# A change to a kernel

A Trainium2 kernel in raw Bass for eight cores. Each change is traced through the code before it is run; then its result is given, and at the end why.

## The inputs

From the reference program:

~~~python
D_MODEL = 1024
BATCH = 1
SEQ = 1024
DEPTH = 1
MIX_WIDTH = D_MODEL
GLA_WIDTH = MIX_WIDTH // 2
GLA_HEADS = 4
GLA_DV = GLA_WIDTH // GLA_HEADS
GLA_DK = GLA_DV // 2
GLA_GATE_RANK = 16
GLA_GATE_NORMALIZER = 16.0
GLA_CHUNK = 64
SB_WIDTH = MIX_WIDTH - GLA_WIDTH
SB_HEAD_DIM = 64
SB_HEADS = SB_WIDTH // SB_HEAD_DIM
SB_BLOCK = 128
MEM_LEN = 256
MEM_HEADS = 4
MEM_HEAD_DIM = D_MODEL // MEM_HEADS
D_FF = -(-8 * D_MODEL // (3 * 256)) * 256
RMS_EPS = 1e-6
GLA_QK_W = GLA_HEADS * GLA_DK
GLA_V_W = GLA_HEADS * GLA_DV
IN_SIZES = (GLA_QK_W, GLA_QK_W, GLA_V_W, GLA_V_W, GLA_GATE_RANK, SB_WIDTH, SB_WIDTH, SB_WIDTH)
D_IN = sum(IN_SIZES)
kernel_name = "hybrid_gla_stickbreaking_memxattn_swiglu"
_drawn_inputs = setup_inputs
def setup_inputs(seed: int = 0) -> dict:
    key = jax.random.key(seed)
    ks = jax.random.split(key, 24)
    f32 = jnp.float32
    def w(k, shape, fan_in):
        return jax.random.normal(k, (DEPTH,) + shape, f32) * (fan_in ** -0.5)
    def gain(k, n):
        return 1.0 + 0.01 * jax.random.normal(k, (DEPTH, n), f32)
    return {
        "x": jax.random.normal(ks[0], (BATCH, SEQ, D_MODEL), f32),
        "mem": jax.random.normal(ks[1], (BATCH, MEM_LEN, D_MODEL), f32),
        "mix_norm_w": gain(ks[2], D_MODEL),
        "w_in": w(ks[3], (D_MODEL, D_IN), D_MODEL),
        "w_gk_up": w(ks[4], (GLA_GATE_RANK, GLA_QK_W), GLA_GATE_RANK),
        "b_gk": 0.1 * jax.random.normal(ks[5], (DEPTH, GLA_QK_W), f32),
        "gla_norm_w": gain(ks[6], GLA_DV),
        "sb_norm_w": gain(ks[7], SB_HEAD_DIM),
        "w_out": w(ks[8], (MIX_WIDTH, D_MODEL), MIX_WIDTH),
        "xattn_norm_w": gain(ks[9], D_MODEL),
        "mem_norm_w": gain(ks[10], D_MODEL),
        "w_mq": w(ks[11], (D_MODEL, D_MODEL), D_MODEL),
        "w_mkv": w(ks[12], (D_MODEL, 2 * D_MODEL), D_MODEL),
        "mq_norm_w": gain(ks[13], MEM_HEAD_DIM),
        "mk_norm_w": gain(ks[14], MEM_HEAD_DIM),
        "w_mo": w(ks[15], (D_MODEL, D_MODEL), D_MODEL),
        "ffn_norm_w": gain(ks[16], D_MODEL),
        "w_gate_up": w(ks[17], (D_MODEL, 2 * D_FF), D_MODEL),
        "w_down": w(ks[18], (D_FF, D_MODEL), D_FF),
    }
def setup_inputs(seed=0):
    import zlib
    import numpy as np
    out = dict(_drawn_inputs(seed))
    spreads = {}
    factors = {'mix_norm_w': 4.708,
     'b_gk': 3.433,
     'gla_norm_w': 8.0,
     'sb_norm_w': 8.0,
     'xattn_norm_w': 8.0,
     'mem_norm_w': 8.0,
     'mq_norm_w': 8.0,
     'mk_norm_w': 8.0,
     'ffn_norm_w': 8.0}
    for name, (base, spread) in spreads.items():
        noise = np.random.default_rng([zlib.crc32(name.encode()), seed]).standard_normal(out[name].shape)
        drawn = base * np.exp(spread * noise) if base else spread * noise
        out[name] = __import__('jax').numpy.asarray(drawn.astype(out[name].dtype))
    for name, factor in factors.items():
        out[name] = (out[name] * factor).astype(out[name].dtype)
    return out
~~~

## The kernel

This version passes the check below. Parts that the changes do not touch are left out, as marked.

~~~python
from contextlib import ExitStack
import concourse.bass as bass
from concourse import mybir
ACT = mybir.ActivationFunctionType
ALU = mybir.AluOpType
AX = mybir.AxisListType
F32 = mybir.dt.float32
F32R = mybir.dt.float32r
BF16 = mybir.dt.bfloat16
CORES = 8
P = 128
SEQ = 1024
D = 1024
KT = D // P
TT = SEQ // P
HALF = 512
# ... lines 17 to 19 left out
GH, GDK, GDV, RANK = 4, 64, 128, 16
SUB = 32
NSUB = P // SUB
GCLAMP = 38.0 * 16.0
MASKED = -1.0e30
SBH, SBD = 8, 64
UNITS = 2 * SBH
CHUNK = 256
NCH = DFF // CHUNK
PRIOR = SEQ - P
# ... lines 30 to 36 stand in the diff
    if _c >= 2:
        PANELS.append((f"dn{_c - 2}", 2))
PANELS += [(f"dn{NCH - 2}", 2), (f"dn{NCH - 1}", 2)]
def piece_table():
    first, n = {}, 0
    for name, count in PANELS:
        first[name] = n
        n += count
    return first, n
FIRST, PIECES = piece_table()
COUNT = dict(PANELS)
def piece_of(name, j):
    if name in ("gu0", "gu1"):
        return FIRST["gu0"] + j // 2 * 4 + (name == "gu1") * 2 + j % 2
    return FIRST[name] + j
def slots(n, extensions):
    free = [(-1, s) for s in range(n)]
    for after, more in extensions:
        free += [(after, n + m) for m in range(more)]
        n += more
    out = []
    for p in range(PIECES):
        before, s = min(free)
        free.remove((before, s))
        out.append((s, before))
        free.append((p, s))
    return out
EXT = [(FIRST["ks"] + 3, 2, 1), (FIRST["wo0"], 4, 2), (FIRST["mo0"], 6, 4)]
RAW_AT = [0 + 4 * s for s in range(9)] + [120, 124] + [68 + 4 * s for s in range(4)] + [148 + 4 * s for s in range(6)]
HI_AT = [36 + 4 * s for s in range(8)] + [128] + [84, 88] + [96 + 4 * s for s in range(4)]
RAW_SLOT = slots(9, [(a, r) for a, r, _ in EXT])
HI_SLOT = slots(8, [(a, h) for a, _, h in EXT])
def split_engines():
    hi, lo = [], []
    for name, count in PANELS:
        for j in range(count):
            p = len(hi)
            if name in ("gu0", "gu1"):
                hi.append("act")
                lo.append("pool" if p - FIRST["gu0"] in (2, 4, 6) else "dve")
            elif name[:2] in ("gu", "dn"):
                c = p % 6
                hi.append("dve" if c == 5 else "act")
                lo.append("pool" if c in (1, 4) else "dve")
            else:
                hi.append("dve" if name == "mv0" or name in ("vs", "mq1", "mv1") and j >= 2 else "act")
                lo.append("dve" if name == "mv1" and j >= 2 else "pool" if p % 2 or name in ("mk1", "mv0", "wo0") else "dve")
    return hi, lo
HI_ON, LO_ON = split_engines()
# ... lines 86 to 99 stand in the diff
    if _g == 2:
        GROUPS.append(("S", 1))
    if _g == 4:
        GROUPS += [("ga0", 5), ("ga1", 6)]
    if _g == 5:
        GROUPS += [("go0", 7), ("go1", 4)]
GROUPS += [(f"z{u}", (2, 0, 1)[u % 3]) for u in range(UNITS)] + [(f"aT{u}", 3 + u % 2) for u in range(UNITS)] + [("o", 5)]
GROUPS += [(f"mem{g}", 6 + g % 2) for g in range(6)]
GROUPS += [("mixT0", 0), ("mixT1", 1), ("wo0", 2), ("wo1", 3), ("x2T0", 0), ("kh0", 6), ("kh1", 7), ("kh2", 4), ("kh3", 5),
           ("x2T1", 1), ("mq0", 2), ("mq1", 3), ("qT0", 6), ("mem6", 4), ("qT1", 7), ("sc0", 0), ("sc1", 1), ("mem7", 5),
           ("pT0", 2), ("pT1", 3), ("ov0", 6), ("ov1", 7), ("mo0", 2), ("mo1", 3), ("x3T0", 0), ("x3T1", 1)]
GROUPS += [(f"gu{c}", 4 + c % 3) for c in range(NCH)] + [(f"hT{c}", c % 2) for c in range(NCH)] + [("dn0", 2), ("dn1", 3)]
def bank_table():
    table, had = {}, [0] * 8
    for name, bank in GROUPS:
        table[name] = (bank, had[bank])
        had[bank] += 1
    return table
BANK = bank_table()
# ... lines 119 to 125 stand in the diff
            n += 1
            count[p] = n
    return group, count
USED_GROUP, USED_COUNT = last_uses()
class Steps:
    def __init__(self, eng, sem):
        self.eng, self.sem, self.done = eng, sem, 0
# ... lines 133 to 138 left out
def build(nc, io):
    with ExitStack() as ctx:
# ... lines 141 to 149 left out
        xhi = at("xhi", X, [P, KT, SEQ], F32R)
        xraw = at("xraw", X + 32, [P, KT, SEQ])
        xlo = at("xlo", X + 32, [P, KT, SEQ], F32R)
        XN = 132
        xn = [at(f"xn{s}", XN + 4 * s, [P, D]) for s in range(4)]
        xthi = [at(f"xthi{s}", XN + 8 + 4 * s, [P, D], F32R) for s in range(2)]
        xtlo = [at(f"xtlo{s}", XN + 4 * s, [P, D], F32R) for s in range(2)]
        ks = at("ks", XN, [P, 4, SEQ])
        kslo = at("kslo", XN, [P, 4, SEQ], F32R)
        kshi = at("kshi", X + 28, [P, 4, SEQ], F32R)
        G = 148
        kg = at("kg", G, [P, 2, SEQ])
        pre = at("pre", G + 8, [P, 2, SEQ])
        gt = at("gt", G + 16, [P, 2, SEQ])
        lrt = at("lrt", G + 16, [2 * RANK, SEQ])
        ktokhi = at("ktokhi", G + 8, [P, TT - 1, 256], F32R)
        ktoklo = at("ktoklo", G + 16, [P, TT - 1, 256], F32R)
# ... lines 167 to 178 left out
        V = 172
        vs = at("vs", V, [P, TT, 512])
# ... lines 181 to 184 left out
        diag = at("diag", V + 17.5, [P, TT, P])
# ... lines 186 to 190 left out
        qsThi = at("qsThi", 195, [P, 4, P], F32R)
        gout = at("gout", 190, [P, 512])
        vgo = at("vgo", 192, [P, 512])
        qgT = at("qgT", 194, [P, 2, P])
        qtok = at("qtok", 195, [P, 768])
        wgu2 = at("wgu2", 195, [2 * RANK, 256])
        state = at("state", 198, [P, 2, P])
        csum = at("csum", 199, [P, 2, P + 1])
        rb = at("rb", 200.125, [P, SEQ])
# ... lines 200 to 203 left out
        el = [at(f"el{i}", X + 2 * i, [P, HALF]) for i in range(3)]
        spl = [at(f"spl{i}", X + 6 + 2 * i, [P, HALF]) for i in range(2)]
        cs = [at(f"cs{i}", X + 10 + 2 * i, [P, HALF]) for i in range(2)]
        att = [at(f"att{i}", X + 14 + 2 * i, [P, HALF]) for i in range(3)]
# ... lines 208 to 216 left out
        C = 204.125
        ident = at("ident", C, [P, P])
        ones = at("ones", C + 0.5, [P, P])
# ... lines 220 to 224 left out
        ssq, lnv, rstd, rstd8 = small[:, 0:10], small[:, 10:20], small[:, 20:30], small[:, 30:31]
# ... lines 226 to 232 left out
        ps_all = ctx.enter_context(nc.psum_tensor("ps_all", [P, 8, HALF], F32))
        def bank(name):
            return ps_all[:, BANK[name][0], :]
# ... lines 236 to 241 left out
        wcols_landed, wgu_landed, mem_landed = sem("wcols_landed"), sem("wgu_landed"), sem("mem_landed")
# ... lines 243 to 245 left out
        xn_landed = [sem(f"xn_landed{s}") for s in range(4)]
        xn_squared, xn_used = sem("xn_squared"), sem("xn_used")
        ones_ready = sem("ones_ready")
        consts_ready, kgw_hi, kgw_lo, x_hi, x_lo = (sem(n) for n in ("consts_ready", "kgw_hi", "kgw_lo", "x_hi", "x_lo"))
        rstd_ready, diag_ready, log_ready, sums_ready = (sem(n) for n in ("rstd_ready", "diag_ready", "log_ready", "sums_ready"))
        lrt_ready, decay_ready, kdec_ready = sem("lrt_ready"), sem("decay_ready"), sem("kdec_ready")
        kt_hi, xt_hi, xt_lo, y_hi, y_lo = (sem(n) for n in ("kt_hi", "xt_hi", "xt_lo", "y_hi", "y_lo"))
        qs_hi, ks_hi, ks_lo, ks_lo_late = (sem(n) for n in ("qs_hi", "ks_hi", "ks_lo", "ks_lo_late"))
# ... lines 254 to 263 left out
        def wait_full(eng, name):
            b, n = BANK[name]
            eng.wait_ge(bank_full[b], n + 1)
# ... lines 267 to 269 left out
        def wait_bank(eng, name):
            b, n = BANK[name]
            if n:
                eng.wait_ge(bank_free[b], n)
        def full(name):
            return bank_full[BANK[name][0]]
        def freed(name):
            return bank_free[BANK[name][0]]
# ... lines 278 to 296 left out
        def column_parts(k):
            return [slice(0, HALF), slice(HALF, SEQ)] if k == 0 else [slice(0, SEQ)]
        block = ctx.enter_context(nc.Block())
        @block.sync
        def _(sp):
            def piece(p):
                s, before = RAW_SLOT[p]
                if before >= 0:
                    wait_used(sp, before)
                sp.dma_start(raw[s][:], io["weights"][p]).then_inc(raw_landed[s], 16)
            def pieces(a, b):
                for p in range(a, b):
                    piece(p)
            def tile(n, src):
                if n >= 4:
                    sp.wait_ge(xn_squared, n - 3)
                sp.dma_start(xn[n % 4][:], src).then_inc(xn_landed[n % 4], 16)
            def earlier_tile(t):
                if t < 2:
                    sp.wait_ge(xn_squared, TT + 1 + t)
                else:
                    sp.wait_ge(xn_used, t - 1)
                sp.dma_start(xn[t % 2][:], io["x_n"][t + 1]).then_inc(xn_landed[t % 2], 16)
            for k in range(KT):
                for n, c in enumerate(column_parts(k)):
                    sp.dma_start(xraw[:, k, c], io["x_t"][k][:, c]).then_inc(x_landed[k + KT * n], 16)
                    if k == 0 and n == 0:
                        sp.dma_start(wcols[:], io["wcols"]).then_inc(wcols_landed, 16)
                    if k % 2 == 0 and n == 0:
                        sp.dma_start(kgraw[:, k:k + 2, :], io["w_kg"][:, k:k + 2, :]).then_inc(kgw_landed[k // 2], 16)
# ... lines 327 to 336 stand in the diff
            for t in range(2):
                earlier_tile(t)
            pieces(FIRST["ks"], FIRST["ks"] + 4)
            for t in range(2, TT - 1):
                earlier_tile(t)
            pieces(FIRST["mk0"], FIRST["mk1"])
            wait_full(sp, "go1")
            sp.dma_start(mraw[:], io["mem_t"]).then_inc(mem_landed, 16)
            pieces(FIRST["mk1"], FIRST["mq0"])
            wait_full(sp, "o")
            sp.dma_start(xres[:], io["x_n"][0]).then_inc(xres_landed, 16)
            pieces(FIRST["mq0"], PIECES)
# ... lines 349 to 353 left out
        def _(pool):
            st = Steps(pool, pool_step)
            pool.memset(ones[:], 1.0).then_inc(ones_ready, 1)
# ... lines 357 to 367 left out
            pool.tensor_copy(negm_b[:], negm[:]).then_inc(consts_ready, 1)
            for p in range(PIECES):
                if p == FIRST["mv0"]:
                    for f in range(2, 4):
                        pool.wait_ge(ks_hi, f + 1)
                        pool.tensor_tensor(kslo[:, f, :], ks[:, f, :], kshi[:, f, :].bitcast(F32), ALU.subtract).then_inc(ks_lo_late, 1)
# ... lines 374 to 378 left out
        def _(pe):
# ... lines 380 to 386 left out
            def panel_k(name, k, per):
                p, w = piece_of(name, k // per), 1024 // per
                c = slice((k % per) * w, (k % per + 1) * w)
                return p, w_hi_of(p)[:, c], w_lo_of(p)[:, c]
            def token_group(name, group, dst, s_hi, s_lo, per=2, wait_k=None, last_use=True, ks_=range(KT)):
                for k in ks_:
# ... lines 393 to 400 left out
                    if k == KT - 1:
                        ins.then_inc(full(group), 1)
                    elif last_use and k % per == per - 1:
                        ins.then_inc(w_used, 1)
            def transposes(group, srcs, wait=True):
# ... lines 406 to 410 left out
                ins.then_inc(full(group), 1)
            pe.wait_ge(ones_ready, 1)
            for _ in range(WARM_UP):
                pe.matmul(bank("rb0")[:, 0:P], ones[:], ones[:], start=True, stop=True)
            def key_products(k, keys, m, first, last):
                for hf in range(2):
                    if first:
                        pe.wait_ge(x_hi, hf + 1)
                    for f in range(2):
                        c, fc, g = slice(hf * HALF, (hf + 1) * HALF), slice(f * P, (f + 1) * P), f"kg{f}{hf}"
                        ins = pe.matmul(bank(g), keys[:, k, fc], m[:, k, c], start=first, stop=last, skip_group_check=True)
                        if last:
                            ins.then_inc(full(g), 1)
            def gate_products(k, m, first, last):
                for hf in range(2):
                    c, g = slice(hf * HALF, (hf + 1) * HALF), f"gk{hf}"
                    ins = pe.matmul(bank(g)[0:2 * RANK, :], gkhl[:, k, :], m[:, k, c], start=first, stop=last, skip_group_check=True)
                    if last:
                        ins.then_inc(full(g), 1)
# ... lines 430 to 433 left out
                key_products(k, kghi, xhi, k == 0, False)
                pe.wait_ge(kgw_lo, k // 2 + 1)
                key_products(k, kglo, xhi, False, False)
                gate_products(k, xhi, k == 0, False)
                pe.wait_ge(x_lo, k + 1)
                key_products(k, kghi, xlo, False, k == KT - 1)
                gate_products(k, xlo, False, k == KT - 1)
# ... lines 441 to 469 stand in the diff
                    transposes("qgT", [qtok[:, 512 + j * P:512 + (j + 1) * P] for j in range(2)])
                if t == TT - 2:
                    pe.wait_ge(kdec_ready, 1)
# ... lines 473 to 478 stand in the diff
                for k in ks_:
                    p, s_hi, s_lo = panel_k("ks", k, 2)
                    if k == 0:
                        wait_bank(pe, f"ks{g}")
                    if g == 0 and k % 2 == 0:
                        split_ready(p)
                    c, fc = slice(hf * HALF, (hf + 1) * HALF), slice(f * P, (f + 1) * P)
                    ins = three(bank(f"ks{g}"), s_hi[:, fc], s_lo[:, fc], xhi[:, k, c], xlo[:, k, c], k == 0, k == KT - 1)
                    if g == 7 and k % 2 and k < KT - 1:
                        ins.then_inc(w_used, 1)
                    if k == KT - 1:
                        ins.then_inc(full(f"ks{g}"), 1)
            for t in range(TT - 1):
# ... lines 492 to 495 left out
                pe.wait_ge(xt_hi, t + 1)
                pe.wait_ge(xt_lo, t + 1)
                wait_evacuated(pe, f"kT{t // 2}")
                for k in range(KT):
# ... lines 500 to 502 left out
                    ins = three(bank(y)[:, (k % 2) * 256:(k % 2 + 1) * 256], xthi[t % 2][:, kc], xtlo[t % 2][:, kc], ktokhi[:, t, :],
                                ktoklo[:, t, :], t == 0 and k % 2 == 0, t == TT - 2)
                    if t == TT - 2 and k % 2:
                        ins.then_inc(full(y), 1)
                if t < TT - 2:
# ... lines 508 to 510 left out
            for k in range(KT):
# ... lines 512 to 514 left out
                p, m_hi, m_lo = panel_k("vg", k, 2)
# ... lines 516 to 518 left out
                if k == KT - 1:
                    ins.then_inc(full("S"), 1)
                elif k % 2:
                    ins.then_inc(w_used, 1)
            def gla_scores(a, b):
                for n in range(a, b):
# ... lines 525 to 532 left out
                    if n % (2 * NSUB) == 2 * NSUB - 1:
                        ins.then_inc(full(f"ga{r}"), 1)
            def gla_outputs():
# ... lines 536 to 538 left out
                wait_evacuated(pe, "vg")
                for r in range(2):
# ... lines 541 to 548 left out
                    ins.then_inc(full(g), 1)
# ... lines 550 to 557 left out
            def scores(u):
                h, hf = u // 2, u % 2
# ... lines 560 to 563 left out
                if u == 0:
                    wait_evacuated(pe, "qsT")
                wait_bank(pe, f"z{u}")
                rows, c = slice(64 * r, 64 * r + 64), slice(hf * HALF, (hf + 1) * HALF)
                ins = three(bank(f"z{u}"), qsThi[rows, pr, :], qsTlo[rows, pr, :], kshi[rows, pr, c], kslo[rows, pr, c], True, hf == 1)
                if hf == 0:
                    ins = pe.matmul(bank(f"z{u}")[:, 0:P], ident_b[:], negm_b[:], start=False, stop=True, skip_group_check=True)
                ins.then_inc(full(f"z{u}"), 1)
# ... lines 572 to 574 left out
            def values(u, tiles):
                h, hf = u // 2, u % 2
                for j in tiles:
                    if j == 0:
                        wait_evacuated(pe, f"aT{u}")
                        if u == 0:
                            wait_bank(pe, "o")
                            for t in range(6, TT):
                                wait_evacuated(pe, f"vs{t}")
                    ins = pe.matmul(bank("o")[:, h * SBD:(h + 1) * SBD], attT[u % 2][:, j, :], vs[:, 4 * hf + j, h * SBD:(h + 1) * SBD],
                                    start=u == 0 and j == 0, stop=hf == 1 and j == 3, skip_group_check=True)
                    if j == 3:
                        ins.then_inc(full("o") if u == UNITS - 1 else sb_av, 1)
# ... lines 588 to 647 left out
            for n in range(2):
# ... lines 649 to 656 left out
                ins.then_inc(full(f"sc{n}"), 1)
# ... lines 658 to 661 left out
            for n in range(2):
# ... lines 663 to 670 left out
                ins.then_inc(full(f"ov{n}"), 1)
# ... lines 672 to 676 left out
            def down(c):
# ... lines 678 to 680 left out
                for f, n in [(f, n) for n in range(2) for f in range(2)] if last else [(f, n) for f in range(2) for n in range(2)]:
                    p = piece_of(f"dn{c}", f)
# ... lines 683 to 685 left out
                    cc = slice(n * HALF, (n + 1) * HALF)
                    ins = three(bank(f"dn{n}"), hidhi[c % 2][:, f, :], hidlo[c % 2][:, f, :], w_hi_of(p)[:, cc], w_lo_of(p)[:, cc],
                                c == 0 and f == 0, last and f == 1)
                    if last and f == 1:
                        ins.then_inc(full(f"dn{n}"), 1)
# ... lines 691 to 705 left out
        def _(act):
            st = Steps(act, act_step)
            def high(name, first=0, count=None):
                for j in range(first, COUNT[name] if count is None else first + count):
                    p = piece_of(name, j)
                    if HI_ON[p] == "act":
                        landed(act, p)
                        may_write_hi(act, p)
                        act.activation(w_hi_of(p)[:], raw[RAW_SLOT[p][0]][:], ACT.Identity).then_inc(hi_made["act"], 1)
            def squares(a, b):
                for t in range(a, b):
                    act.wait_ge(xn_landed[t % 4], 16 * (t // 4 + 1))
                    act.activation(xn[t % 4][:], xn[t % 4][:], ACT.Square, accum_out=ssq[:, t:t + 1]).then_inc(xn_squared, 1)
            def inverse_root(dst, ln, src, scale, ready):
                st.mark(act.activation(ln, src, ACT.Ln, bias=EPS, scale=scale))
                st.settle()
                act.activation(dst, ln, ACT.Exp, scale=-0.5).then_inc(ready, 1)
            act.preload_act_table_set("natural_log_exp_and_others")
            act.wait_ge(wcols_landed, 16)
            for k in range(KT):
                for n, c in enumerate(column_parts(k)):
                    act.wait_ge(x_landed[k + KT * n], 16)
                    act.activation(xhi[:, k, c], xraw[:, k, c], ACT.Identity, scale=wcols[:, WC_MIX + k:WC_MIX + k + 1]).then_inc(x_hi, 1)
                    if k % 2 == 0 and n == 0:
# ... lines 730 to 764 stand in the diff
            st.mark(act.activation(gt[:], pre[:], ACT.Abs))
            st.settle()
# ... lines 767 to 793 stand in the diff
                act.activation(ktokhi[:, t, :], bank(f"kT{t // 2}")[:, (t % 2) * 256:(t % 2 + 1) * 256], ACT.Identity,
                               scale=rstd[:, t + 1:t + 2]).then_inc(kt_hi, 1)
            earlier_high(0)
            earlier_high(1)
            value_tile(6)
            value_tile(7)
            high("ks")
            wait_full(act, "vg")
            act.activation(vgo[:], bank("vg"), ACT.Identity, scale=rstd[:, 0:1]).then_inc(freed("vg"), 1)
            for t in range(2, TT - 1):
                earlier_high(t)
            for b in range(4):
                wait_evacuated(act, f"y{b}")
                act.activation(yhi[:, 2 * b:2 * b + 2, :], yraw[:, 2 * b:2 * b + 2, :], ACT.Identity).then_inc(y_hi, 1)
            act.wait_ge(gx_ready, 1)
            act.activation(kx[:], kx[:], ACT.Exp, scale=1.0 / 16)
            act.activation(qx[:], qx[:], ACT.Exp, scale=1.0 / 16).then_inc(ge_ready, 1)
            high("mk0")
# ... lines 812 to 818 left out
            for k in range(KT):
                act.activation(mhi[:, k, :], mraw[:, k, :], ACT.Identity, scale=wcols[:, WC_MEM + k:WC_MEM + k + 1]).then_inc(mem_hi, 1)
            def memory_out(g):
                wait_full(act, f"mem{g}")
                dst = (kraw if g < 4 else vmem)[:, g % 2, (g // 2 % 2) * HALF:(g // 2 % 2 + 1) * HALF]
                if g == 0:
                    wait_full(act, "go1")
                act.activation(dst, bank(f"mem{g}"), ACT.Identity, scale=rstd[:, TT + g % 2:TT + g % 2 + 1]).then_inc(freed(f"mem{g}"), 1)
# ... lines 827 to 830 left out
            for u in range(UNITS + 3):
# ... lines 832 to 838 left out
                if u < UNITS:
                    st.settle(absolute[u])
                    exped[u] = st.mark(act.activation(el[u % 3][:], el[u % 3][:], ACT.Exp, scale=-1.0))
# ... lines 842 to 846 left out
                if u in (0, 1, 2, 4):
                    high("mk1", (0, 1, 2, 4).index(u), 1)
                if 12 <= u < 16:
                    high("wo0", u - 12, 1)
# ... lines 851 to 857 left out
                if u == 18:
                    st.settle(last)
                    inverse_root(krs, kln, kss, 1.0 / 256, kr_ready)
                    high("wo1", 0, 1)
            def turned_high(which, n):
                buf = "a" if which in ("mix", "ov") else "b"
                wait_evacuated(act, turned_group(which, n))
                act.activation(hT[buf][0][:, 4 * n:4 * n + 4, :], hT32[buf][:, 4 * n:4 * n + 4, :], ACT.Identity).then_inc(hT_hi, 1)
# ... lines 866 to 872 left out
            high("wo1", 1)
            high("mq0")
            def sum_of_squares(n, sums, squared):
                act.activation(osq[:].rearrange("p h d -> p (h d)"), xres[:, n * HALF:(n + 1) * HALF], ACT.Square,
# ... lines 877 to 880 left out
            high("mq1", 0, 2)
# ... lines 882 to 887 left out
            high("mv1", 0, 2)
            for q in range(4):
                wait_full(act, f"kh{q}")
                act.wait_ge(kcomb_ready, 1)
                for k in range(2):
                    ins = act.activation(khat[:, 2 * q + k, :], bank(f"kh{q}")[:, k * MEM:(k + 1) * MEM], ACT.Identity, scale=kcomb[:, k:k + 1])
                ins.then_inc(freed(f"kh{q}"), 1)
# ... lines 895 to 900 left out
            for n in range(2):
                wait_full(act, f"qT{n}")
                act.activation(qT[:, 4 * n:4 * n + 4, :].rearrange("p k t -> p (k t)"), bank(f"qT{n}"), ACT.Copy).then_inc(freed(f"qT{n}"), 1)
            high("mo0", 0, 2)
            for n in range(2):
                act.wait_ge(nb_ready, n + 1)
                for h in range(2 * n, 2 * n + 2):
                    ins = act.activation(prob[:, h, :], bank(f"sc{n}")[:, (h % 2) * MEM:(h % 2 + 1) * MEM], ACT.Exp, bias=nb[:, h:h + 1],
                                         scale=rq[:, h:h + 1], accum_out=den[:, h:h + 1])
                    if h % 2:
                        ins.then_inc(freed(f"sc{n}"), 1)
            high("mo0", 2)
            for n in range(2):
# ... lines 914 to 917 left out
                act.activation(probt[:, 4 * n:4 * n + 4, :].rearrange("p k t -> p (k t)"), bank(f"pT{n}"), ACT.Copy).then_inc(freed(f"pT{n}"), 1)
            high("mo1", 0, 1)
            turned_high("ov", 0)
            turned_high("ov", 1)
            high("mo1", 1)
            high("gu0", 0, 2)
            high("gu1", 0, 2)
            high("gu0", 2)
# ... lines 926 to 929 left out
            high("gu1", 2)
# ... lines 931 to 936 left out
            high("gu2")
            act.wait_ge(r3_ready, 1)
            def gate(c):
# ... lines 940 to 942 left out
                act.activation(sgate[c % 2][:], bank(f"gu{c}")[:, 0:CHUNK], ACT.Silu, scale=r3).then_inc(f_gate, 1)
            def hidden_high(c):
                wait_full(act, f"hT{c}")
                if c >= 2:
                    wait_used(act, FIRST[f"dn{c - 2}"] + 1)
                act.activation(hidhi[c % 2][:].rearrange("p f t -> p (f t)"), bank(f"hT{c}")[:, 0:CHUNK], ACT.Identity).then_inc(f_hi, 1)
            for c in range(NCH + 1):
                if c < NCH:
                    gate(c)
                    if c == 0:
                        high("dn0")
                if c >= 1:
                    hidden_high(c - 1)
                if 0 < c < NCH:
                    high(f"dn{c}")
                if c + 3 < NCH:
                    high(f"gu{c + 3}")
        @block.vector
        def _(dve):
            st = Steps(dve, dve_step)
            def low(name, first=0, count=None):
                for j in range(first, COUNT[name] if count is None else first + count):
                    p = piece_of(name, j)
                    if HI_ON[p] == "dve":
                        landed(dve, p)
                        may_write_hi(dve, p)
                        dve.tensor_copy(w_hi_of(p)[:], raw[RAW_SLOT[p][0]][:]).then_inc(hi_made["dve"], 1)
                    if LO_ON[p] == "dve":
                        dve.wait_ge(hi_made[HI_ON[p]], HI_COUNT[p])
                        dve.tensor_tensor(w_lo_of(p)[:], raw[RAW_SLOT[p][0]][:], w_hi_of(p)[:].bitcast(F32),
                                          ALU.subtract).then_inc(lo_made["dve"], 1)
            dve.wait_ge(wcols_landed, 16)
            for k in range(KT):
                if k % 2 == 0:
                    dve.wait_ge(kgw_hi, k // 2 + 1)
                    dve.tensor_tensor(kglo[:, k:k + 2, 0:256], kgraw[:, k:k + 2, 0:256], kghi[:, k:k + 2, :].bitcast(F32), ALU.subtract)
                    dve.tensor_tensor(gkhl[:, k:k + 2, RANK:2 * RANK], kgraw[:, k:k + 2, 256:272], gkhl[:, k:k + 2, 0:RANK].bitcast(F32),
                                      ALU.subtract).then_inc(kgw_lo, 1)
# ... lines 981 to 993 stand in the diff
                wait_evacuated(dve, f"gk{hf}")
                dve.tensor_tensor(lrt[:, c], lrt[:, c], rb[0:2 * RANK, c], ALU.mult).then_inc(lrt_ready, 1)
            for f in range(2):
                for hf in range(2):
# ... lines 998 to 1005 stand in the diff
            st.settle()
            st.mark(dve.memset(gt[:, :, 0:1], 0.0))
            for f in range(2):
                dve.tensor_tensor_scan(out=csum[:, f, 1:P + 1], data0=pre[:, f, 0:P], data1=pre[:, f, 0:P], initial=0.0,
                                       op0=ALU.add, op1=ALU.bypass)
            for f in range(2):
# ... lines 1012 to 1025 stand in the diff
            wait_full(dve, "kT3")
            for t in range(TT - 1):
                g = f"kT{t // 2}"
                dve.wait_ge(kt_hi, min(t // 2 * 2 + 2, TT - 1))
                ins = dve.scalar_tensor_tensor(out=ktoklo[:, t, :], in0=bank(g)[:, (t % 2) * 256:(t % 2 + 1) * 256],
                                               scalar=rstd[:, t + 1:t + 2], in1=ktokhi[:, t, :].bitcast(F32), op0=ALU.mult, op1=ALU.subtract)
                if t % 2 or t == TT - 2:
                    ins.then_inc(freed(g), 1)
            earlier_low(0)
            earlier_low(1)
            low("ks")
            for t in range(2, TT - 1):
                earlier_low(t)
            def key_tile(g):
                f, c = g // 2, slice((g % 2) * HALF, (g % 2 + 1) * HALF)
                wait_full(dve, f"ks{g}")
                dve.tensor_tensor(ks[:, f, c], bank(f"ks{g}"), rb[:, c], ALU.mult).then_inc(freed(f"ks{g}"), 1)
            def scale_columns(dst, src, col, n, width):
                return dve.tensor_tensor(dst, src.rearrange("p (k c) -> p k c", k=n),
                                         wcols[:, col:col + n].unsqueeze(2).to_broadcast([P, n, width]), ALU.mult)
            for b in range(4):
# ... lines 1047 to 1050 left out
                scale_columns(yraw[:, 2 * b:2 * b + 2, :], bank(f"y{b}"), WC_MIX + 2 * b, 2, 256).then_inc(freed(f"y{b}"), 1)
# ... lines 1052 to 1062 left out
            ins.then_inc(freed("S"), 1)
# ... lines 1064 to 1075 left out
            dve.tensor_tensor(kx[:], kx[:], kg[:, :, 0:P].unsqueeze(2).to_broadcast([P, 2, NSUB, P]), ALU.mult)
            dve.tensor_tensor(qx[:, 0:2], qx[:, 0:2], qgT[:].unsqueeze(1).to_broadcast([P, 2, 2, P]), ALU.mult).then_inc(gm_ready, 1)
            key_tile(3)
            key_tile(4)
            low("mk0", 0, 2)
            for r in range(2):
                wait_full(dve, f"ga{r}")
                dve.tensor_tensor(at_sb[:, r], bank(f"ga{r}")[:, 0:2 * P].rearrange("p (a i) -> p a i", a=2),
                                  gmask[:].unsqueeze(1).to_broadcast([P, 2, P]), ALU.mult).then_inc(freed(f"ga{r}"), 1)
            low("mk0", 2)
            key_tile(5)
            dve.wait_ge(gr_ready, 1)
            for h in (0, 2, 1, 3):
                g = gout[:, h * GDV:(h + 1) * GDV]
                ins = dve.scalar_tensor_tensor(out=g, in0=bank(f"go{h % 2}")[:, h // 2 * GDV:(h // 2 + 1) * GDV], scalar=grs[:, h:h + 1],
                                               in1=g, op0=ALU.mult, op1=ALU.mult)
                if h == 2:
                    ins.then_inc(freed("go0"), 1)
            ins.then_inc(freed("go1"), 1)
            for k in range(KT):
                dve.wait_ge(mem_hi, k + 1)
                dve.scalar_tensor_tensor(out=mlo[:, k, :], in0=mraw[:, k, :], scalar=wcols[:, WC_MEM + k:WC_MEM + k + 1],
                                         in1=mhi[:, k, :].bitcast(F32), op0=ALU.mult, op1=ALU.subtract).then_inc(mem_lo, 1)
            st.mark(dve.tensor_tensor(kcomb, wcols[:, WC_MQ:WC_MQ + 2], wcols[:, WC_MK:WC_MK + 2], ALU.mult))
            st.settle()
            dve.tensor_scalar(kcomb, kcomb, 1.0 / 16, None, ALU.mult).then_inc(kcomb_ready, 1)
            key_tile(6)
            def keys_high(f):
                wait_full(dve, "ks7")
                wait_evacuated(dve, f"ks{2 * f}")
                wait_evacuated(dve, f"ks{2 * f + 1}")
                dve.tensor_copy(kshi[:, f, :], ks[:, f, :]).then_inc(ks_hi, 1)
            def keys_low(f):
                dve.wait_ge(ks_hi, f + 1)
                dve.tensor_tensor(kslo[:, f, :], ks[:, f, :], kshi[:, f, :].bitcast(F32), ALU.subtract).then_inc(ks_lo, 1)
# ... lines 1111 to 1114 left out
            def log_weight(u):
# ... lines 1116 to 1118 left out
                dve.tensor_tensor(att[u % 3][:], bank(f"z{u}"), cs[u % 2][:], ALU.subtract).then_inc(freed(f"z{u}"), 1)
            for u in range(UNITS + 3):
                if 1 <= u <= UNITS:
                    log_weight(u - 1)
                if u < UNITS:
# ... lines 1124 to 1128 left out
                    before = cs[(u - 1) % 2][:, HALF - 1:HALF] if u % 2 else 0.0
                    scanned[u] = st.mark(dve.tensor_tensor_scan(out=cs[u % 2][:], data0=spl[u % 2][:], data1=spl[u % 2][:], initial=before,
                                                                op0=ALU.add, op1=ALU.bypass))
                if 3 <= u:
# ... lines 1133 to 1135 left out
                    dve.tensor_copy(attT[(u - 3) % 2][:].rearrange("p j q -> p (j q)"), bank(f"aT{u - 3}")).then_inc(freed(f"aT{u - 3}"), 1)
# ... lines 1137 to 1143 left out
            def turned_scaled(which, n):
# ... lines 1145 to 1155 left out
                ins.then_inc(freed(g), 1)
# ... lines 1157 to 1167 left out
            dve.tensor_tensor(os_[:], bank("o").rearrange("p (h d) -> p h d", d=SBD), ors.unsqueeze(2).to_broadcast([P, SBH, SBD]),
                              ALU.mult).then_inc(freed("o"), 1)
# ... lines 1170 to 1178 left out
            def residual(group, n):
                wait_full(dve, group)
                c = slice(n * HALF, (n + 1) * HALF)
                dve.tensor_tensor(xres[:, c], xres[:, c], bank(group), ALU.add).then_inc(freed(group), 1)
# ... lines 1183 to 1197 left out
            for n in range(2):
                wait_full(dve, f"mq{n}")
                dve.tensor_copy(q_sb[:, n * HALF:(n + 1) * HALF], bank(f"mq{n}")).then_inc(freed(f"mq{n}"), 1)
# ... lines 1201 to 1203 left out
            dve.tensor_scalar(qss, qss, r2sq, None, ALU.mult).then_inc(rq_arg, 1)
            low("mv1", 3)
            dve.wait_ge(rq_ln, 1)
            dve.tensor_scalar(rq, qln, r2, None, ALU.mult).then_inc(rq_ready, 1)
            dve.wait_ge(rq_ready, 1)
            for n in range(2):
# ... lines 1210 to 1213 left out
                dve.scalar_tensor_tensor(out=nb[:, h], in0=mx[:, h], scalar=-1.0, in1=rq[:, h], op0=ALU.mult, op1=ALU.mult).then_inc(nb_ready, 1)
# ... lines 1215 to 1218 left out
            for n in range(2):
                h = slice(2 * n, 2 * n + 2)
                dve.tensor_tensor(prob[:, h, :], prob[:, h, :], rden[:, h].unsqueeze(2).to_broadcast([P, 2, MEM]), ALU.mult).then_inc(p_ready, 1)
# ... lines 1222 to 1241 left out
            def hidden(c):
# ... lines 1243 to 1246 left out
                dve.scalar_tensor_tensor(out=hid[c % 2][:], in0=bank(f"gu{c}")[:, CHUNK:2 * CHUNK], scalar=r3, in1=sgate[c % 2][:],
                                         op0=ALU.mult, op1=ALU.mult).then_inc(freed(f"gu{c}"), 1)
            def hidden_low(c):
                dve.wait_ge(f_hi, c + 1)
                dve.tensor_tensor(hidlo[c % 2][:].rearrange("p f t -> p (f t)"), bank(f"hT{c}")[:, 0:CHUNK],
                                  hidhi[c % 2][:].rearrange("p f t -> p (f t)").bitcast(F32), ALU.subtract).then_inc(freed(f"hT{c}"), 1)
# ... lines 1253 to 1265 left out
def lay_out(inputs):
# ... lines 1267 to 1287 left out
    order = sorted((piece_of(name, j), name, j) for name, count in PANELS for j in range(count))
    weights = np.stack([made[name][j] for _, name, j in order])
    kg = np.concatenate([w_in[:, COL_KG:COL_KG + 256], w_in[:, COL_GK:COL_GK + RANK]], axis=1)
# ... lines 1291 to 1323 left out
~~~

## The check

Each version is built for the chip and then run in the instruction-level simulator with its race detector on. The run must end, and the outputs must be finite and agree with the reference within bounds. A version can fail by a data race, a semaphore race, a deadlock, NaN or inf, wrong values, a read of memory that it has not written, or a refusal by the build. The simulator fills memory that was never written with NaN and refuses most reads of bytes that still belong to an earlier tile.

## Change 1, to the kernel above

~~~diff
--- before.py
+++ after.py
@@ -30,7 +30,7 @@
 WARM_UP = 10
 COL_QG, COL_KG, COL_VG, COL_GG, COL_GK, COL_QS, COL_KS, COL_VS = 0, 256, 512, 1024, 1536, 1552, 2064, 2576
 WC_MIX, WC_XA, WC_MEM, WC_FFN, WC_GLA, WC_SB, WC_MQ, WC_MK, WC_BGK, WC_N = 0, 8, 16, 24, 32, 33, 34, 36, 38, 40
-PANELS = [("gg", 4), ("qs", 4), ("qg", 2), ("vs", 4), ("vg", 4), ("ks", 4), ("mk0", 4), ("mk1", 4), ("mv0", 4),
+PANELS = [("vs", 4), ("gg", 4), ("qs", 4), ("qg", 2), ("vg", 4), ("ks", 4), ("mk0", 4), ("mk1", 4), ("mv0", 4),
           ("wo0", 4), ("wo1", 4), ("mq0", 4), ("mq1", 4), ("mv1", 4), ("mo0", 4), ("mo1", 4)]
 for _c in range(NCH):
     PANELS.append((f"gu{_c}", 4))
@@ -86,14 +86,15 @@
 HI_COUNT = [HI_ON[:p + 1].count(HI_ON[p]) for p in range(PIECES)]
 LO_COUNT = [LO_ON[:p + 1].count(LO_ON[p]) for p in range(PIECES)]
 OUT_PARTS = [(0, 0, HALF), (1, HALF, HALF + CHUNK), (1, HALF + CHUNK, 2 * HALF)]
-GROUPS = [("kg00", 0), ("kg01", 1), ("kg10", 2), ("kg11", 3), ("gk0", 4), ("gk1", 5), ("gg", 6), ("rb0", 7), ("rb1", 4),
-          ("qs", 5), ("gate00", 0), ("gate01", 1), ("gate10", 2), ("gate11", 3), ("qg", 6)]
+GROUPS = [("kg00", 0), ("kg01", 1), ("kg10", 2), ("kg11", 3), ("gk0", 4), ("gk1", 5)]
 for _t in range(TT):
-    if _t == 1:
-        GROUPS += [("qsT", 4), ("qgT", 5)]
+    if _t == TT - 3:
+        GROUPS += [("qsT", 5), ("qgT", 4)]
     if _t == TT - 2:
         GROUPS += [(f"kT{b}", b) for b in range(4)]
     GROUPS.append((f"vs{_t}", 7 - _t % 2))
+    GROUPS += {0: [("rb0", 4), ("rb1", 5)], 1: [("gg", 4)] + [(f"gate{f}{hf}", 2 * f + hf) for f in range(2) for hf in range(2)],
+               2: [("qs", 5)], 3: [("qg", 4)]}.get(_t, [])
 GROUPS += [("vg", 0), ("y0", 4), ("y1", 5), ("y2", 7), ("y3", 6)]
 for _g in range(8):
     GROUPS.append((f"ks{_g}", (2, 3, 0, 4, 2, 3, 0, 1)[_g]))
@@ -119,7 +120,9 @@
 def last_uses():
     ends = {"vs": f"vs{TT - 1}", "vg": "S", "ks": "ks7", "mk0": "mem1", "mk1": "mem3", "mv0": "mem5", "mv1": "mem7"}
     group, count, n = {}, {}, 0
-    for p, name, j in sorted((piece_of(name, j), name, j) for name, pieces in PANELS for j in range(pieces)):
+    order = sorted((piece_of(name, j), name, j) for name, pieces in PANELS for j in range(pieces))
+    order.sort(key=lambda piece: FIRST["vg"] - 1 if piece[1] == "vs" else piece[0])
+    for p, name, j in order:
         if j == COUNT[name] - 1 and name[:2] != "dn":
             group[p] = ends.get(name, name)
         else:
@@ -327,10 +330,10 @@
             sp.dma_start(wgu2[:], io["w_gk_up2"]).then_inc(wgu_landed, 16)
             for t in range(4):
                 tile(t, io["x_n"][t])
-            pieces(0, 4)
+            pieces(FIRST["vs"], FIRST["vs"] + 4)
             for t in range(4, TT):
                 tile(t, io["x_n"][t])
-            pieces(4, 13)
+            pieces(FIRST["gg"], 13)
             for t in range(2):
                 tile(TT + t, io["mem_n"][t])
             pieces(13, FIRST["ks"])
@@ -441,29 +444,28 @@
             def own(name, group, per=2, width=512, ks_=range(KT), last_use=True):
                 token_group(name, group, bank(group)[:, 0:width], lambda k: xhi[:, k, 0:P], lambda k: xlo[:, k, 0:P], per, ks_=ks_,
                             last_use=last_use)
-            own("gg", "gg")
-            pe.wait_ge(consts_ready, 1)
-            pe.wait_ge(diag_ready, 1)
-            for hf in range(2):
-                wait_bank(pe, f"rb{hf}")
-                for t in range(4):
-                    ins = pe.matmul(bank(f"rb{hf}")[:, t * P:(t + 1) * P], ones[:], diag[:, 4 * hf + t, :], start=True, stop=True)
-                ins.then_inc(full(f"rb{hf}"), 1)
-            own("qs", "qs")
-            pe.wait_ge(wgu_landed, 16)
-            for f in range(2):
+            def rstd_rows():
+                pe.wait_ge(consts_ready, 1)
+                pe.wait_ge(diag_ready, 1)
                 for hf in range(2):
-                    g = f"gate{f}{hf}"
-                    pe.wait_ge(lrt_ready, hf + 1)
-                    wait_bank(pe, g)
-                    pe.matmul(bank(g), wgu2[:, f * P:(f + 1) * P], lrt[:, hf * HALF:(hf + 1) * HALF], start=True,
-                              stop=True).then_inc(full(g), 1)
-            own("qg", "qg", 4, 256)
+                    wait_bank(pe, f"rb{hf}")
+                    for t in range(4):
+                        ins = pe.matmul(bank(f"rb{hf}")[:, t * P:(t + 1) * P], ones[:], diag[:, 4 * hf + t, :], start=True, stop=True)
+                    ins.then_inc(full(f"rb{hf}"), 1)
+            def gates():
+                pe.wait_ge(wgu_landed, 16)
+                for f in range(2):
+                    for hf in range(2):
+                        g = f"gate{f}{hf}"
+                        pe.wait_ge(lrt_ready, hf + 1)
+                        wait_bank(pe, g)
+                        pe.matmul(bank(g), wgu2[:, f * P:(f + 1) * P], lrt[:, hf * HALF:(hf + 1) * HALF], start=True,
+                                  stop=True).then_inc(full(g), 1)
             def decayed_keys(b):
                 transposes(f"kT{b}", [gt[:, pr, t * P:(t + 1) * P] for t in range(2 * b, min(2 * b + 2, TT - 1)) for pr in range(2)])
             for t in range(TT):
                 tk = slice(t * P, (t + 1) * P)
-                if t == 1:
+                if t == TT - 3:
                     wait_evacuated(pe, "qs")
                     transposes("qsT", [qtok[:, j * P:(j + 1) * P] for j in range(4)])
                     wait_evacuated(pe, "qg")
@@ -473,6 +475,15 @@
                     for b in range(4):
                         decayed_keys(b)
                 token_group("vs", f"vs{t}", bank(f"vs{t}"), lambda k: xhi[:, k, tk], lambda k: xlo[:, k, tk], last_use=t == TT - 1)
+                if t == 0:
+                    rstd_rows()
+                if t == 1:
+                    own("gg", "gg")
+                    gates()
+                if t == 2:
+                    own("qs", "qs")
+                if t == 3:
+                    own("qg", "qg", 4, 256)
             own("vg", "vg", last_use=False)
             def key_group(g, ks_=range(KT)):
                 f, hf = g // 2, g % 2
@@ -730,35 +741,34 @@
                         act.wait_ge(kgw_landed[k // 2], 16)
                         act.activation(kghi[:, k:k + 2, :], kgraw[:, k:k + 2, 0:256], ACT.Identity)
                         act.activation(gkhl[:, k:k + 2, 0:RANK], kgraw[:, k:k + 2, 256:272], ACT.Identity).then_inc(kgw_hi, 1)
+            def value_tile(t):
+                wait_full(act, f"vs{t}")
+                act.activation(vs[:, t, :], bank(f"vs{t}"), ACT.Identity, scale=rstd[:, t:t + 1]).then_inc(freed(f"vs{t}"), 1)
             squares(0, 4)
-            high("gg")
+            high("vs")
             squares(4, TT)
             act.wait_ge(xn_squared, TT)
             inverse_root(rstd[:, 0:TT], lnv[:, 0:TT], ssq[:, 0:TT], 1.0 / D, rstd_ready)
             for hf in range(2):
                 wait_full(act, f"gk{hf}")
                 act.activation(lrt[:, hf * HALF:(hf + 1) * HALF], bank(f"gk{hf}")[0:2 * RANK, :], ACT.Copy).then_inc(freed(f"gk{hf}"), 1)
-            high("qs")
+            high("gg")
             for hf in range(2):
                 wait_full(act, f"rb{hf}")
                 act.activation(rb[:, hf * HALF:(hf + 1) * HALF], bank(f"rb{hf}"), ACT.Copy).then_inc(freed(f"rb{hf}"), 1)
+            act.wait_ge(rstd_ready, 1)
+            value_tile(0)
+            value_tile(1)
+            high("qs")
             wait_full(act, "gg")
             act.activation(gout[:], bank("gg"), ACT.Silu, scale=rstd[:, 0:1]).then_inc(freed("gg"), 1)
-            high("qg")
             act.preload_act_table_set("natural_log_exp_and_others")
-            high("vs", 0, 2)
             for f in range(2):
                 for hf in range(2):
                     g = f"gate{f}{hf}"
                     wait_full(act, g)
                     act.activation(pre[:, f, hf * HALF:(hf + 1) * HALF], bank(g), ACT.Identity,
                                    bias=wcols[:, WC_BGK + f:WC_BGK + f + 1]).then_inc(freed(g), 1)
-            high("vs", 2)
-            wait_full(act, "qs")
-            act.wait_ge(diag_ready, 1)
-            act.activation(qtok[:, 0:512], bank("qs"), ACT.Identity, scale=rstd8).then_inc(freed("qs"), 1)
-            wait_full(act, "qg")
-            act.activation(qtok[:, 512:768], bank("qg")[:, 0:256], ACT.Identity, scale=rstd8).then_inc(freed("qg"), 1)
             for f in range(2):
                 for hf in range(2):
                     wait_evacuated(act, f"gate{f}{hf}")
@@ -767,27 +777,28 @@
             st.mark(act.activation(gt[:], gt[:], ACT.Exp, scale=-1.0))
             st.settle()
             act.activation(gt[:], gt[:], ACT.Ln, bias=1.0).then_inc(log_ready, 1)
-            def value_tile(t):
-                wait_full(act, f"vs{t}")
-                act.activation(vs[:, t, :], bank(f"vs{t}"), ACT.Identity, scale=rstd[:, t:t + 1]).then_inc(freed(f"vs{t}"), 1)
-            value_tile(0)
-            wait_full(act, "qsT")
-            act.activation(qsThi[:].rearrange("p j t -> p (j t)"), bank("qsT"), ACT.Identity).then_inc(qs_hi, 1)
-            high("vg", 0, 2)
-            value_tile(1)
+            high("qg")
+            value_tile(2)
+            wait_full(act, "qs")
+            act.wait_ge(diag_ready, 1)
+            act.activation(qtok[:, 0:512], bank("qs"), ACT.Identity, scale=rstd8).then_inc(freed("qs"), 1)
             act.wait_ge(sums_ready, 1)
             act.activation(gt[:, :, 0:PRIOR], gt[:, :, 0:PRIOR], ACT.Exp, scale=1.0 / 16).then_inc(decay_ready, 1)
+            value_tile(3)
+            high("vg", 0, 2)
+            wait_full(act, "qg")
+            act.activation(qtok[:, 512:768], bank("qg")[:, 0:256], ACT.Identity, scale=rstd8).then_inc(freed("qg"), 1)
             high("vg", 2)
-            def earlier_high(t):
-                act.wait_ge(xn_landed[t % 2], 16 * (4 + t // 2))
-                act.activation(xthi[t % 2][:], xn[t % 2][:], ACT.Identity).then_inc(xt_hi, 1)
-            value_tile(2)
-            value_tile(3)
             squares(TT, TT + 2)
             act.wait_ge(xn_squared, TT + 2)
             inverse_root(rstd[:, TT:TT + 2], lnv[:, TT:TT + 2], ssq[:, TT:TT + 2], 1.0 / D, rstd_ready)
             value_tile(4)
+            wait_full(act, "qsT")
+            act.activation(qsThi[:].rearrange("p j t -> p (j t)"), bank("qsT"), ACT.Identity).then_inc(qs_hi, 1)
             value_tile(5)
+            def earlier_high(t):
+                act.wait_ge(xn_landed[t % 2], 16 * (4 + t // 2))
+                act.activation(xthi[t % 2][:], xn[t % 2][:], ACT.Identity).then_inc(xt_hi, 1)
             for t in range(TT - 1):
                 if t % 2 == 0:
                     wait_full(act, f"kT{t // 2}")
@@ -981,13 +992,13 @@
                 dve.wait_ge(x_hi, k + 2)
                 dve.scalar_tensor_tensor(out=xlo[:, k, :], in0=xraw[:, k, :], scalar=wcols[:, WC_MIX + k:WC_MIX + k + 1],
                                          in1=xhi[:, k, :].bitcast(F32), op0=ALU.mult, op1=ALU.subtract).then_inc(x_lo, 1)
-            low("gg")
+            low("vs")
             dve.wait_ge(consts_ready, 1)
             dve.wait_ge(rstd_ready, 1)
             for t in range(TT):
                 dve.tensor_scalar(diag[:, t, :], ident[:], rstd[:, t:t + 1], None, ALU.mult)
             dve.tensor_scalar(rstd8, rstd[:, 0:1], GDK ** -0.5, None, ALU.mult).then_inc(diag_ready, 1)
-            low("qs")
+            low("gg")
             for hf in range(2):
                 c = slice(hf * HALF, (hf + 1) * HALF)
                 wait_evacuated(dve, f"rb{hf}")
@@ -998,8 +1009,7 @@
                     c, g = slice(hf * HALF, (hf + 1) * HALF), f"kg{f}{hf}"
                     wait_full(dve, g)
                     dve.tensor_tensor(kg[:, f, c], bank(g), rb[:, c], ALU.mult).then_inc(freed(g), 1)
-            low("qg")
-            low("vs")
+            low("qs")
             dve.wait_ge(log_ready, 1)
             st.mark(dve.scalar_tensor_tensor(out=pre[:], in0=pre[:], scalar=0.0, in1=gt[:], op0=ALU.min, op1=ALU.subtract))
             st.mark(dve.memset(csum[:, :, 0:1], 0.0))
@@ -1012,14 +1022,15 @@
                 ins = dve.tensor_tensor_scan(out=gt[:, f, 1:PRIOR], data0=pre[:, f, P:SEQ - 1], data1=pre[:, f, P:SEQ - 1],
                                              initial=0.0, op0=ALU.add, op1=ALU.bypass)
             ins.then_inc(sums_ready, 1)
+            low("qg")
+            low("vg")
+            dve.wait_ge(decay_ready, 1)
+            dve.tensor_tensor(gt[:, :, 0:PRIOR], gt[:, :, 0:PRIOR], kg[:, :, P:SEQ], ALU.mult).then_inc(kdec_ready, 1)
             dve.wait_ge(qs_hi, 1)
             dve.tensor_tensor(qsTlo[:].rearrange("p j t -> p (j t)"), bank("qsT"), qsThi[:].rearrange("p j t -> p (j t)").bitcast(F32),
                               ALU.subtract).then_inc(freed("qsT"), 1)
             wait_full(dve, "qgT")
             dve.tensor_copy(qgT[:].rearrange("p j t -> p (j t)"), bank("qgT")[:, 0:256]).then_inc(freed("qgT"), 1)
-            low("vg")
-            dve.wait_ge(decay_ready, 1)
-            dve.tensor_tensor(gt[:, :, 0:PRIOR], gt[:, :, 0:PRIOR], kg[:, :, P:SEQ], ALU.mult).then_inc(kdec_ready, 1)
             def earlier_low(t):
                 dve.wait_ge(xt_hi, t + 1)
                 dve.tensor_tensor(xtlo[t % 2][:], xn[t % 2][:], xthi[t % 2][:].bitcast(F32), ALU.subtract).then_inc(xt_lo, 1)
~~~

### Trace

1. The diff, in order.
 - `PANELS`: "vs" moves to the front, so pieces are vs 0-3, gg 4-7, qs 8-11, qg 12-13, vg 14-17, ks 18-21.
 - `GROUPS`: rb0, gg, qg, qgT go to bank 4; rb1, qs, qsT to bank 5; the vs tiles stay on banks 7 and 6; the gates stay on 0-3.
 - `last_uses`: vs pieces are sorted with key `FIRST["vg"] - 1` = 13.
 - SP: `pieces(FIRST["vs"], FIRST["vs"] + 4)`, then `pieces(FIRST["gg"], 13)`.
 - PE: `rstd_rows`, gg with `gates`, qs and qg now follow value tiles 0, 1, 2 and 3; qsT/qgT move to t=5.
 - ACT: `value_tile` is defined earlier; vs, gg, qs, qg splits and evacuations (`vs`, `gout`, `qtok`, `pre`, `qsThi`) are reordered.
 - DVE: `low` calls are reordered; the kdec product precedes the qsT/qgT evacuations.

2. Bank order. Bank 4 in `GROUPS`: gk0 (0), rb0 (1), gg (2), qg (3), qgT (4), then y0. PE issues gk0, rb0 after vs0, gg after vs1, qg after vs3, qgT at t=5. Bank 5: gk1, rb1, qs, qsT, y1, issued gk1, rb1, qs after vs2, qsT at t=5. Bank 7 takes vs0, vs2, vs4, vs6 and bank 6 takes vs1, vs3, vs5, vs7. Numbering agrees with issue order.

3. Does the warm-up disturb anything? It writes `bank("rb0")[:, 0:P]`, now bank 4, where gk0 accumulates later. The Trainium skill page on PSUM says a `first_mm` matmul clears the written bits over its bank and quadrants and overwrites, and PE matmuls complete in program order. gk0 opens with `start=first` at k=0 over its 32 rows, so the stale sums are overwritten.

4. Can the earlier `value_tile(0)` write over live bytes? `vs` is at 172, 8*512*4 = 16 KiB, to 188. Lines 181-184, which may place other tensors there, are left out. kghi, kglo and gkhl are last read by PE before gk1 is full. ACT waits `wait_full(act, f"gk{hf}")` for both halves before any value tile, so PE reads of the key weights are complete by then even if they share those bytes.

5. Does `gout` clash with `diag`? diag spans 189.5 to 193.5 and gout 190 to 192. ACT waits for both rb groups full before the Silu into gout; PE's diag reads are over at that point. `vgo` at 192 comes later still. `qtok` (195 to 198) covers `wgu2` (195 to 196): qtok is first written after `wait_full(act, "qs")`, and PE issued `gates()` at t=1, before qs. `qsThi` overwrites qtok bytes only after `wait_full(act, "qsT")`, whose transposes read them; the qgT transposes read `qtok[:, 512:768]`, at 197 to 198, outside qsThi's 195 to 197.

6. Slot assignment, run by hand for the high parts. `slots(8, ...)` starts with free (-1,0) to (-1,7). Pieces 0-7 (vs 0-3, gg 0-3) take them and return (0,0) to (7,7). The first extension enters with after = `FIRST["ks"] + 3` = 21, so it is no candidate. Piece 8 (qs piece 0) takes `min(free)` = (0,0): slot 0, before = 0. Raw side: `slots(9, ...)` gives pieces 0-8 fresh slots, and piece 9 (qs piece 1) gets (0,0) as well. The diff leaves `slots` as it was.

7. When is piece 0 used up? `last_uses` order: gg 4-7, qs 8-11, qg 12, then vs 0-3, then piece 13 (ties at key 13 keep vs first by stable sort). Last pieces of panels go by group, the others count: gg 4,5,6 give 1,2,3; qs 8,9,10 give 4,5,6; qg 12 gives 7; vs 0,1,2 give 8,9,10. So piece 0 is released at `w_used` = 8. This agrees with PE: `last_use=t == TT - 1` makes vs increment `w_used` only at t=7.

8. Does anything needed before t=7 wait on piece 0? PE runs vs0, rstd_rows, vs1, gg, gates, vs2, then `own("qs", "qs")` at t=2. The gg group increments `w_used` at k=1,3,5, giving 3. qs k=0 needs the split of piece 8. On ACT, `high("qs")` for piece 8 runs `landed(act, p)` and `may_write_hi(act, p)`. The body of `may_write_hi` is left out, but its slot table says slot 0 held piece 0, whose release is `w_used` ≥ 8. PE is at 3 and reaches 8 only through vs7, five tiles after qs. ACT stands there.

9. Could the omitted helper let piece 8 through? The SP route is independent and printed: `if before >= 0: wait_used(sp, before)` ahead of the raw load. SP runs `pieces(FIRST["gg"], 13)`: pieces 4-8 load; piece 9 has before = 0, so SP waits for use of piece 0 at count 8. PE at qs k=2 needs piece 9's high and low parts (`piece_of("qs", 1)` = 9). Even if qs k=1 had raised `w_used` to 4, it could not pass 4 before piece 9 lands. SP waits for PE at vs7, PE waits for ACT and Pool on piece 9, and those wait for SP. The cycle closes without the hidden line.

10. Is the path up to that point free of an earlier stop? PE vs0 needs vs pieces, loaded in fresh slots, and split by `high("vs")` and `low("vs")`. rstd_rows waits diag_ready, produced after low("vs") and rstd_ready. vs1, gg: pieces 4-7 sit in fresh slots; `high("gg")` precedes ACT's rb waits and needs only gk, already full. gates wait lrt_ready and freed kg banks, both from DVE after low("gg"). vs2 needs vs0 freed, and `value_tile(0)` precedes `high("qs")`. All progress, then qs stops. ACT never reaches the gg evacuation, which follows `high("qs")`.

11. Remaining places, briefly. The DVE swap of kdec and qsT/qgT waits on decay_ready, from ACT before qsT evacuation, so it adds no cycle of its own. `qsT` at t=5 waits qs and qg evacuated, both placed before `value_tile(4)` on ACT.

12. Weighing: steps 2 to 5 find no ordering fault in the accesses that run. Steps 6 to 9 give a dependency cycle on every schedule: slots reused in piece order, while vs, now first, is released last. The forecast is a hang at the qs projection after value tile 2.

Verdict before the run: it deadlocks (chance of passing: 3 in 100).

### Result

The version deadlocked.

~~~text
DeadlockException: Deadlock detected!
simulate(): machine quiescent with 30 timeline(s) still parked — deadlock:
  core 0 I-236: parked on SemWait { wait: SyncWait { sync_type: semaphore, id: 141, ant_name: Some("w_used"), wait_mode: sem_ge_imm, wait_value: Some(8), wait_reg: None }, receive_overhead_ns: 0 }
  core 0 I-3412: parked on SemWait { wait: SyncWait { sync_type: semaphore, id: 141, ant_name: Some("w_used"), wait_mode: sem_ge_imm, wait_value: Some(8), wait_reg: None }, receive_overhead_ns: 8 }
  core 0 I-4213: parked on SemWait { wait: SyncWait { sync_type: semaphore, id: 137, ant_name: Some("hi_made_act"), wait_mode: sem_ge_imm, wait_value: Some(7), wait_reg: None }, receive_overhead_ns: 7 }
[cut]
~~~

## Trying a fix

Steps 6 to 9 hold: both `w_used` waits for 8 (I-236, I-3412) fit piece 9's load and piece 8's high part, and `hi_made_act` 7 is piece 8's. The listing is cut. `slots` must hand out slots in release order, with vs after qg.

~~~diff
--- before.py
+++ after.py
@@ -51,14 +51,16 @@
     return FIRST[name] + j
 def slots(n, extensions):
-    free = [(-1, s) for s in range(n)]
+    def released(p):
+        return FIRST["vg"] - 0.5 if FIRST["vs"] <= p < FIRST["vs"] + COUNT["vs"] else p
+    free = [(-1, s, -1) for s in range(n)]
     for after, more in extensions:
-        free += [(after, n + m) for m in range(more)]
+        free += [(after, n + m, after) for m in range(more)]
         n += more
     out = []
     for p in range(PIECES):
-        before, s = min(free)
-        free.remove((before, s))
+        rank, s, before = min(free)
+        free.remove((rank, s, before))
         out.append((s, before))
-        free.append((p, s))
+        free.append((released(p), s, p))
     return out
 EXT = [(FIRST["ks"] + 3, 2, 1), (FIRST["wo0"], 4, 2), (FIRST["mo0"], 6, 4)]
~~~

High parts 8 to 17 then follow pieces 4 to 13, and raw pieces 9 to 17 follow 4 to 12; vs slots go first to ks. The half step matters: rank 13 would give piece 17 a vs slot, and ACT would wait for vs7 before `value_tile(5)`. Counts and slot totals stay. The risk is a race or overlap in left-out lines that the deadlock hid, chiefly the earlier value tiles; it weighs moderately. Chance of passing: 85 in 100.

The patched version passed the check.

The pass confirms that slots handed out in release order end the cycle, and in the simulator the overlaps the forecast feared in left-out lines raised no fault; the patched version was not run on a chip. The patch cures the fault, adds no wait and gives up no part of the change. The half step was not run apart from the rest. Its reason leans on the unprinted body of `may_write_hi`.

## Why change 1 failed

The rule comes from the code: `min(free)` in `slots` stands for the earliest release only while piece numbers rise in the order of release. A slot may be handed on only if its last holder can be released without the new piece.

Before the change "gg" came first and panels were released in piece order, so the piece number served as the release order. A chip would hang too, since the cycle consists of the kernel's own waits (not run).

The trace in hindsight. Steps 6 to 9 decided it, and they hold. Step 8 rested on the unprinted body of `may_write_hi`; the second wait for 8 supports that reading, and step 9 already closed the cycle through SP's printed `if before >= 0: wait_used(sp, before)`. The failing run could not test the overlaps of steps 4 and 5 past the stop; the patched version leaves those lines as they are and passed.

To carry over. When a reordered panel is used long after its neighbours, check that the slot allocator gives no piece a slot whose last holder is released only after that piece has been used, and compare the count waited for with what the consumer has reached.
